# A change to a kernel

A Trainium2 kernel in raw Bass. Each change is traced through the code before it is run; then its result is given, and at the end why.

## The inputs

From the reference program:

~~~python
D_MODEL = 1024
BATCH = 1
SEQ = 512
DEPTH = 1
NSA_HEADS = 8
NSA_KV_GROUPS = 2
NSA_HPG = NSA_HEADS // NSA_KV_GROUPS
NSA_HEAD_DIM = 64
N_NSA_BRANCH = 3
CMP_LEN = 32
CMP_STRIDE = 16
CMP_HIDDEN = 128
SLC_LEN = 64
SLC_TOPK = 16
WINDOW = 512
Q_BLOCK = 128
FORCE_SCORE = 1.0e4
GLA_HEADS = 4
GLA_DK = 64
GLA_DV = 128
GLA_GATE_RANK = 16
GLA_GATE_TAU = 16.0
GLA_CHUNK = 64
ROPE_THETA = 500000.0
ROPE_DIM = NSA_HEAD_DIM // 4
D_FF = (8 * D_MODEL + 3 * 256 - 1) // (3 * 256) * 256
EPS = 1e-6
NEG_INF = -1e30
NSA_Q_COLS = NSA_HEADS * NSA_HEAD_DIM
NSA_KV_COLS = N_NSA_BRANCH * 2 * NSA_KV_GROUPS * NSA_HEAD_DIM
NSA_GATE_COLS = NSA_HEADS * N_NSA_BRANCH
GLA_QK_COLS = GLA_HEADS * GLA_DK
GLA_V_COLS = GLA_HEADS * GLA_DV
MERGE_COLS = 2 * D_MODEL
IN_COLS = NSA_Q_COLS + NSA_KV_COLS + NSA_GATE_COLS + 2 * GLA_QK_COLS + 2 * GLA_V_COLS + GLA_GATE_RANK + MERGE_COLS
DEPTH_2 = 4
N_MIXERS = 3
N_MLA_LAYERS = (DEPTH_2 + 2) // 3
N_SWA_LAYERS = (DEPTH_2 + 1) // 3
def setup_inputs(seed=0):
    out = dict(first_inputs(seed))
    for name, value in second_inputs(seed + 1).items():
        if name != "x":
            out[name + "_2"] = value
    return out
def setup_inputs(seed=0):
    import zlib
    import numpy as np
    out = dict(_drawn_inputs(seed))
    spreads = {}
    factors = {'norm_mix': 3.541,
     'cmp_pe_k': 8.0,
     'cmp_pe_v': 3.364,
     'gla_gate_b': 3.56,
     'gla_norm': 7.549,
     'norm_ffn': 4.023,
     'norm_final': 2.828,
     'mla_q_norm_2': 8.0,
     'mla_kv_norm_2': 8.0,
     'swa_sinks_2': 8.0}
    for name, (base, spread) in spreads.items():
        noise = np.random.default_rng([zlib.crc32(name.encode()), seed]).standard_normal(out[name].shape)
        drawn = base * np.exp(spread * noise) if base else spread * noise
        out[name] = jnp.asarray(drawn.astype(out[name].dtype))
    for name, factor in factors.items():
        out[name] = (out[name] * factor).astype(out[name].dtype)
    return out
~~~

## The kernel

This version passes the check below. Parts that the changes do not touch are left out, as marked.

~~~python
import numpy as np
import concourse.bass as bass
from concourse import mybir
from contextlib import ExitStack
F = mybir.dt.float32
R = mybir.dt.float32r
B16 = mybir.dt.bfloat16
I32 = mybir.dt.int32
ALU = mybir.AluOpType
ACT = mybir.ActivationFunctionType
AX = mybir.AxisListType
mult, add, sub = ALU.mult, ALU.add, ALU.subtract
T = 512
# ... lines 14 to 33 left out
def tile(i):
    return slice(128 * i, 128 * i + 128)
def half(h):
    return slice(64 * (h % 2), 64 * (h % 2) + 64)
# ... lines 38 to 50 left out
    def next(self, *key):
        self.n += self.by
        if key and not self.counted:
            self.values[key] = self.n
        return (self.sem, self.by)
    def now(self):
        return (self.sem, self.n)
    def at(self, *key):
        return (self.sem, self.values[key] if self.counted else self.values.get(key, 0))
# ... lines 60 to 62 left out
    def wait_ge(self, *events):
        for sem, value in events:
            if value > self.seen.get(sem.name, 0):
                self.raw.wait_ge(sem, value)
                self.seen[sem.name] = value
def paced_steps(n, jobs, slots, score, value, after=lambda p: [], gates=False):
# ... lines 69 to 88 left out
    for p in range(n):
# ... lines 90 to 104 left out
        if p + 2 < n:
            before(after(p + 2))
            fill(p)
    return steps + ([("out", n - 1)] if gates else [])
def program(nc, A, out):
    top = ExitStack()
    with top:
# ... lines 112 to 114 left out
        def alloc(cm, name, shape, dt=F, side="left"):
            names[name] = names.get(name, 0) + 1
            return cm.enter_context(nc.sbuf_tensor(f"{name}_{names[name]}", shape, dt, side=side))
        XT = (alloc(top, "XTh", [128, 8, T], R), alloc(top, "XTl", [128, 8, T], R))
        Wh = [alloc(top, "Wh", [128, PIECE], R) for i in range(W_SLOTS)]
        Wl = [alloc(top, "Wl", [128, PIECE], R) for i in range(W_SLOTS)]
# ... lines 121 to 125 left out
        PS = [top.enter_context(nc.psum_tensor(f"PS{i}", [128, 512], F)) for i in range(8)]
        IDN = CST[:, C_ID:C_ID + 128]
        x_in = A["x"].rearrange("o (i p) d -> p (o i) d", p=128)
        def attention(cm, depth=2):
            return [alloc(cm, "P", [128, 2, 1280]) for _ in range(depth)], alloc(cm, "PT", [128, 2, 1280]), alloc(cm, "sm", [128, 24])
        def splits(cm, name, shape, **k):
            return [alloc(cm, name + "hl"[i], shape, R, **k) for i in range(2)]
        with ExitStack() as cm:
            H0 = alloc(cm, "H", [128, 2, D])
            LR, GW2 = alloc(cm, "LR", [16, T]), alloc(cm, "W2", [16, 256])
            WARM, ONES, ROW = alloc(cm, "warm", [128, T], B16), alloc(cm, "ones", [128, 128]), alloc(cm, "row", [128, D])
        with ExitStack() as cm:
            OB, OA = splits(cm, "OB", [128, 4, T]), splits(cm, "OA", [128, 4, T])
            with ExitStack() as c1:
                QR, QT = alloc(c1, "QR", [128, 4, T]), alloc(c1, "QT", [128, 4, T])
                KV = alloc(c1, "KV", [128, NT, T])
                KS = [alloc(c1, "KS", [128, T]) for _ in range(2)]
# ... lines 143 to 145 left out
                with ExitStack() as c2:
                    def new(name, shape):
                        return alloc(c2, name, shape, side="right")
                    GQ, GK = new("GQ", [128, 2, T]), new("GK", [128, 2, T])
# ... lines 150 to 154 left out
                    GC, S, Z, EX, T1 = (new(n, [128, T])[:, :] for n in ("C", "S", "Z", "EX", "T1"))
# ... lines 156 to 160 left out
                    with ExitStack() as c3:
                        Q4 = alloc(c3, "qn", [128, NT, T])
# ... lines 163 to 169 left out
                CT = [alloc(c1, "CT", [32, T]) for _ in range(2)]
                cmp_sm = alloc(c1, "cs", [128, 24])
                NB = [alloc(c1, "nb", [128, T]) for _ in range(7)]
            with ExitStack() as c1:
                MT = splits(c1, "MT", [128, 8, T])
                MG = [alloc(c1, "sg", [128, T]) for _ in range(2)]
# ... lines 176 to 182 left out
        def GF(f):
            return NB[f][:, :] if f < 7 else GB[:, 1, 0:T]
        def split(x):
            return x.rearrange("p (h c) -> p h c", h=2)
        with ExitStack() as cm:
            FS = splits(cm, "FS", [128, 7, PAIRS, 256])
            HT = [t.rearrange("p f q t -> p (f q t)")[:, 0:4 * T].rearrange("p (f t) -> p f t", t=T) for t in FS]
            SG = [alloc(cm, "sg", [128, T]) for _ in range(2)]
            HF, SF = (alloc(cm, n, [128, 4, 256]) for n in ("hf", "sf"))
            WP, W13 = alloc(cm, "WP", [128, PAIRS, 2, D]), alloc(cm, "W13", [128, PAIRS, 2, T])
            W4 = alloc(cm, "W4", [128, PAIRS, T])
            H2 = WP[:, 0, :, :]
        with ExitStack() as cm:
            CQ, CK = splits(cm, "CQ", [128, 3, T]), splits(cm, "CK", [128, 2, T])
            m_GT = alloc(cm, "GT", [128, 8, T])
            m_QT, m_KT = alloc(cm, "QT", [128, T]), alloc(cm, "KT", [128, T])
            QRT, KRT = alloc(cm, "QRT", [128, 8, T]), alloc(cm, "KRT", [128, T])
            m_V = alloc(cm, "V", [128, NT, D])
# ... lines 201 to 205 left out
            with ExitStack() as c1:
                QRn = alloc(c1, "QRn", [128, NT, T])
                RT = alloc(c1, "RT", [128, 2, 16, 16])
            m_att = attention(cm)
        with ExitStack() as cm:
            s_QT, s_KT = alloc(cm, "QT", [128, 8, T]), alloc(cm, "KT", [128, 4, T])
            s_V, s_GT = alloc(cm, "V", [128, NT, 256]), alloc(cm, "GT", [128, 8, T])
            SB = [alloc(cm, "SB", [128, 2, T]) for _ in range(2)]
            s_P = [[alloc(cm, "P", [128, 2, T]) for _ in range(2)] for _ in range(2)]
            s_PT = [alloc(cm, "PT", [128, 7, 128]) for _ in range(2)]
# ... lines 216 to 222 stand in the diff
                FZ, FT, FC = (alloc(c1, n, [32, T]) for n in ("FZ", "FT", "FC"))
                FB, FP = alloc(c1, "FB", [32, 1]), alloc(c1, "FP", [32, T], B16)
            f_att = attention(cm)
        GT = {"mla0": m_GT, "swa": s_GT, "fox": f_GT, "mla1": m_GT}
        before = {"mix": "n0", "ffn": "mix", "mla0": "ffn", "swa": "mla0", "fox": "swa", "mla1": "fox"}
        rms = {"n0": H0, "mix": H1, "ffn": None}
        gla_steps = [("scan", 0)]
        beside = {0: ["gv0", "gv1", "gv2", "gv3", "q0", "q1", "q2", "q3", "qr kv0", "kv1"],
# ... lines 231 to 261 left out
        psum_full = signal("psum_full")
        scores_full, turned_full, values_full = signal("scores_full"), signal("turned_full"), signal("values_full")
        by_act, by_dve, by_pool = signal("by_act"), signal("by_dve"), signal("by_pool")
# ... lines 265 to 269 left out
        decay_in = [signal(f"decay_in{p}", 16) for p in range(8)]
        row_zero, row_in = signal("row_zero"), signal("row_in", 16)
        stored = [signal(f"stored{i}", 16) for i in range(NT)]
        signals = [*decay_in, row_zero, row_in, cst_in, *x_loaded, *x_again, *gain_in, *raw_in, *pair_in, weight_hi, weight_lo, weight_used, psum_full, scores_full,
                   turned_full, values_full, by_act, by_dve, by_pool, *gla_in, *cmp_in, mask_in, sink_in, bias_in, *norm_in, *stored]
        pieces, used, bank, due = [], {}, {}, {}
# ... lines 276 to 295 left out
        def tensor(raw):
# ... lines 297 to 304 left out
            def done(signal, *key):
                if not signal.counted:
                    due[signal, key] = min(count[0] + AHEAD + (key[:2] == ("swa", 1)) + 2 * (key == ("fu", 21)), len(used) + W_SLOTS)
# ... lines 308 to 335 left out
            def proj_T(key, src, rhs, ready, *readers):
                i, n, kts = columns(src)
                b = take(key)
                e.wait_ge(weight_lo.at(i), *free(b), *ready)
                for a in range(kts):
                    ins = mm3(PS[b][0:n, :], part(i, a, n), pair(rhs, ALL, a, ALL), a == 0, a == kts - 1)
                ins.then_inc(*done(psum_full, *key))
                used[i] = psum_full.now()
                give(b, *readers)
# ... lines 345 to 407 left out
            def turn_tile(s, i):
                H = rms.get(s)
                src = X[:, i, :] if H is None else H[:, i % 2, :]
                for c in range(2):
                    b = take(("xt", s, i, c))
                    e.wait_ge(by_dve.at("normed", s, i, c), *free(b), cst_in.at("all"))
# ... lines 414 to 447 left out
            def scores(s, p, products, ready):
                bs = {(u, i): take(("score", s, p, u, i)) for i in (1, 2, 3) for u in range(2)}
                places = {(u, i): (bs[u, HOST[i]], c0) for u, i, c0 in SCORES}
                for n, (operands, order) in enumerate(products):
                    last = {(u, HOST[i]): (u, i) for u, i in order} if n == len(products) - 1 else {}
                    for u, i in order:
                        b, c0 = places[u, i]
                        cols = 128 * (i + 1)
                        ends = last.get((u, HOST[i])) == (u, i)
                        e.wait_ge(*free(b), *ready)
                        ins = pe.matmul(PS[b][:, c0:c0 + cols], *operands(u, i, cols), start=n == 0 and i != 0, stop=ends)
                        if ends:
                            ins.then_inc(*done(scores_full, s, p, u, HOST[i]))
                for (u, i), b in bs.items():
                    give(b, (by_act, ("exp", s, p, u, LAST[i])))
            paired = [(u, i) for i in (1, 2, 0, 3) for u in range(2)]
# ... lines 464 to 488 left out
            e.wait_ge(by_dve.at("ones"), row_in.at("all"))
# ... lines 490 to 521 left out
            for nm, c in (("gq", 0), ("ga", 0), ("ga", 1), ("gk", 0), ("gq", 1), ("gk", 1)):
                if nm == "ga":
                    b = take(("ga", c))
                    e.wait_ge(*free(b), gla_in[0].at("all"), by_act.at("lr"))
# ... lines 526 to 536 left out
            def nsa_job(name):
# ... lines 538 to 559 left out
                elif name in ("ck", "cv"):
# ... lines 561 to 563 left out
                    e.wait_ge(cmp_in[j].at("all"), *free(b))
# ... lines 565 to 593 left out
                elif name == "co":
                    for j in range(2):
                        for g in range(2):
                            b = take(("co", j, g))
                            e.wait_ge(by_dve.at("hc", j, 1), cmp_in[j].at("all"), *free(b))
# ... lines 599 to 674 left out
            P, PT, _ = n_att
# ... lines 676 to 762 left out
            for c, (f0, n) in enumerate(CHUNKS):
                for f in range(f0, f0 + n):
                    if f >= 2:
# ... lines 766 to 771 left out
                        proj_T(("fg", f), wg[:, :, tile(f)], XT, [normed("mix", 3)], (by_act, ("fg", f)))
                        proj_T(("fu", f), wu[:, :, tile(f)], XT, [normed("mix", 3)], (by_dve, ("fu", f)))
# ... lines 774 to 777 left out
            def mla(li):
                s = f"mla{li}"
                x_ready = normed(before[s], 3)
                w = by_rows(A["mla_w_in_2"][li])
                P, PT, _ = m_att
                first_N(s, (s, "ca"), w[:, :, 0:336], 336, by_dve)
                proj_N((s, "cb"), cut(w[:, :, 336:672], 336), 336, XT, lambda t: [x_ready], by_dve)
# ... lines 785 to 793 left out
                def prep(x):
                    hs = (2 * x, 2 * x + 1)
                    proj_T((s, "pq", x), [(w_q[:, :, h, 0:64], 64 * j) for j, h in enumerate(hs)], CQ, c_ready, (by_act, (s, "pq", x)))
                    proj_T((s, "pk", x), [(w_kv[:, :, h, 0:64], 64 * j) for j, h in enumerate(hs)], CK, c_ready, (by_dve, (s, "pk", x)))
# ... lines 798 to 818 left out
                def nope(u, i, n):
                    return m_QT[half(u), tile(i)], m_KT[half(u), 0:n]
# ... lines 821 to 825 left out
                for kind, x in mla_steps:
# ... lines 827 to 830 left out
                    elif kind == "score":
                        scores(s, x, [(nope, paired), (turned_part(x), paired)], [by_act.at(s, "pq", x), by_dve.at(s, "pk", x), by_dve.at(s, "ckr"), by_act.at(s, "qt", 3), by_dve.at(s, "qt", 3)])
# ... lines 833 to 839 left out
                outproj(s, by_rows(A["mla_w_out_2"][li]), XT, lambda a: [by_dve.at(s, "out", a)], turned=li == 0)
            mla(0)
            s, x_ready = "swa", [normed("mla0", 3)]
            w = by_rows(A["swa_w_in_2"][0])
            first_T("swa", [((s, "k0"), w[:, :, 1024:1152], [(by_dve, (s, "k0"))])]
                    + [((s, f"q{f}"), w[:, :, tile(f)], [(by_act, (s, f"q{f}"))]) for f in range(3)])
            for kind, x in swa_steps:
                if kind == "job":
                    if x[0] == "g":
                        gate(s, int(x[1]), w[:, :, 1536:2560])
                    elif x[0] == "q":
                        proj_T((s, x), w[:, :, tile(int(x[1]))], XT, x_ready, (by_act, (s, x)))
                    elif x == "v":
                        proj_N((s, "v"), cut(w[:, :, 1280:1536], 256), 256, XT, lambda t: x_ready, by_dve)
                    else:
                        proj_T((s, x), w[:, :, 1152:1280], XT, x_ready, (by_dve, (s, x)))
                elif kind == "score":
                    for t in range(2):
                        bs = [take(("score", s, x, u, t)) for u in range(2)]
                        for i in (2 * t, 2 * t + 1):
                            lo = max(0, i - 1)
                            c0 = 256 * (i % 2)
                            for u, b in enumerate(bs):
                                e.wait_ge(*free(b), by_dve.at(s, f"k{x // 4}"), by_act.at(s, f"q{x}"))
                                ins = pe.matmul(PS[b][:, c0 + (128 if i == 0 else 0):c0 + 256], s_QT[half(u), x, tile(i)],
                                                s_KT[half(u), x // 2, 128 * lo:128 * i + 128], start=True, stop=True)
                                if i % 2:
                                    ins.then_inc(*done(scores_full, s, x, u, t))
# ... lines 868 to 877 left out
                elif kind == "value":
                    b = take((s, "o", x))
                    e.wait_ge(by_act.at("turned", s, x, 1, 0), by_dve.at("turned", s, x, 1, 1), *free(b), by_dve.at(s, "v", 3))
                    for i in range(NT):
                        js = [j for j in (i - 1, i) if j >= 0]
                        for j in js:
                            for u in range(2):
                                ins = pe.matmul(PS[b][half(u), tile(i)], s_V[:, j, 64 * (x // 2):64 * (x // 2) + 64],
                                                s_PT[u][:, BANDS.index((j, i)), :], start=j == js[0], stop=j == i)
                    ins.then_inc(*done(values_full, s, x))
                    give(b, (by_dve, (s, "o", x)))
            outproj(s, by_rows(A["swa_w_out_2"][0]), XT, lambda a: [by_dve.at("swa", "out", a)])
            s, x_ready = "fox", [normed("swa", 3)]
# ... lines 891 to 897 stand in the diff
                    decay_loads[count[0]] = f - (x == "q1")
# ... lines 899 to 905 stand in the diff
                    proj_N((s, "v", f), cut(w[:, :, 2048 + 512 * f:2560 + 512 * f], 512), 512, XT, lambda t: x_ready, by_dve)
            def decay_part(x):
                def operands(u, i, n):
                    r = 64 * (i in (0, 2)) + 32 * u
                    return CX[r:r + 6, x, 0, tile(i)], CX[r:r + 6, x, 1, 0:n]
                return operands
            fox_job("v0")
            for kind, x in fox_steps:
# ... lines 914 to 922 stand in the diff
                    b = take((s, "o", x))
                    e.wait_ge(by_dve.at(s, "v", x // 4, 3), *free(b))
                    values(s, x, PT, lambda u, j: f_V[:, j, 128 * x + 64 * u:128 * x + 64 * u + 64], PS[b], last=[])
                    give(b, (by_dve, (s, "o", x)))
            outproj(s, by_rows(A["fox_w_out_2"][0]), XT, lambda a: [by_dve.at("fox", "out", a)])
            mla(1)
        def scalar(raw):
# ... lines 930 to 932 left out
            def weights(signal, *key):
                rounded(due[signal, key])
            def rounded(n):
                while parts[0] < min(len(pieces), n):
# ... lines 937 to 941 left out
                    act.copy(Wh[i % W_SLOTS][:, 0:m], raw_of(i)[:, 0:m]).then_inc(*weight_hi.next(i))
                    parts[0] += 1
            def after(signal, *key):
                weights(signal, *key)
                e.wait_ge(signal.at(*key))
# ... lines 947 to 951 left out
            def square(s, i, c, ready):
# ... lines 953 to 956 left out
                elif i >= 2 and s != "ffn":
                    after(psum_full, "xt", s, i - 2, 1)
# ... lines 959 to 965 left out
            def turned_tile(s, i, wait=after):
                for c in range(2):
                    wait(psum_full, "xt", s, i, c)
                    ps = bank["xt", s, i, c][:, :].rearrange("p (j t) -> p j t", j=4)
                    act.copy(XT[0][:, 4 * c:4 * c + 4, tile(i)], ps).then_inc(*by_act.next("xt_hi", s, i, c))
# ... lines 971 to 973 left out
            def norm_tail(s):
                for i in range(NT):
                    st = ST[:, i, :]
                    after(psum_full, "y", s, i, 1)
# ... lines 978 to 993 left out
            def high(dst, src, *key):
                act.copy(dst, src).then_inc(*by_act.next(*key))
            def exps(s, p, Ps, sm):
                P = Ps[p % len(Ps)]
                for u, i, c0 in SCORES:
                    n = 128 * (i + 1)
                    if p >= len(Ps):
                        after(turned_full, s, p - len(Ps), 4)
                    weights(scores_full, s, p, u, HOST[i])
# ... lines 1003 to 1012 left out
            def turned(s, p, PT):
                for g in BY_ACT:
                    u = TURNS[g][0][0]
                    base, n = PLACE[TURNS[g][0][1]], 512
                    after(turned_full, s, p, g)
                    if p:
                        after(values_full, s, p - 1)
                    act.copy(PT[:, u, base:base + n], bank["turn", s, p, g][:, 0:n]).then_inc(*by_act.next("turned", s, p, g))
            def gate(s, f):
                after(psum_full, "g", s, f)
                act.activation(GT[s][:, f, :], bank["g", s, f][:, :], ACT.Tanh, scale=0.5).then_inc(*by_act.next("tanh", s, f))
            def gated(s, f):
                after(psum_full, "g", s, 7)
                weights(values_full, s, f)
                e.wait_ge(by_dve.at(s, "o", f))
                high(XT[0][:, f, :], GT[s][:, f, :], "out_hi", s, f)
# ... lines 1029 to 1036 left out
            e.wait_ge(row_zero.at("all"), by_dve.at("row"))
            act.dma_start(ROW[0:1, :], A["norm_mix"]).then_inc(*row_in.next("all"))
# ... lines 1039 to 1054 left out
            act.dma_start(GW2[:, :], A["gla_gate_w2"][0]).then_inc(*gla_in[0].next("all"))
            for c in range(2):
                act.dma_start(BC[:, c:c + 1], A["gla_gate_b"][0, tile(c)].rearrange("(p o) -> p o", o=1)).then_inc(*gla_in[1].next("all"))
            act.dma_start(GG[:, :], A["gla_norm"].broadcast_to([128, 128])).then_inc(*gla_in[2].next("all"))
            act.dma_start(MK[:, :, :], A["cst"][:, C_GLA:C_DIST].rearrange("p (m n) -> p m n", m=8)).then_inc(*gla_in[3].next("all"))
# ... lines 1060 to 1064 left out
            act.copy(LR[:, :], bank["lr",][32:48, :]).then_inc(*by_act.next("lr"))
# ... lines 1066 to 1068 left out
            for c in range(2):
                after(psum_full, "gq", c)
                act.mul(GQ[:, c, :], bank["gq", c][:, :], 0.125).then_inc(*by_act.next("gq", c))
                after(psum_full, "gk", c)
                act.copy(GK[:, c, :], bank["gk", c][:, :]).then_inc(*by_act.next("gk", c))
            for j, nm in enumerate("kv"):
                for g in range(2):
                    act.dma_start(PF[j][:, 64 * g:64 * g + 64], A[f"cmp_pe_{nm}"][0]).then_inc(*cmp_in[j].next("all"))
                act.dma_start(CW2[j][:, :], A[f"cmp_{nm}_w2"][0]).then_inc(*cmp_in[j].next("all"))
            act.dma_start(MC[:, :, :, :], A["cmask"].rearrange("p (u i n) -> p u i n", u=2, i=NT)).then_inc(*mask_in.next("all"))
            def nsa_job(name):
# ... lines 1080 to 1094 left out
                elif name in ("ck", "cv"):
# ... lines 1096 to 1098 left out
                    for u in range(2):
                        act.copy(KF8[64 * u:64 * u + 64, :, 35:67], bank["c", j][64:128, u:512:2].rearrange("p (q r) -> p r q", r=8)).then_inc(*by_act.next("c_in", j))
# ... lines 1101 to 1155 left out
            for kind, x in nsa_steps:
# ... lines 1157 to 1161 left out
                elif kind == "score":
                    a, c = x // 2, x % 2
                    if c == 0:
                        if a:
                            c_turn(a - 1)
                        weights(psum_full, "cmp", a)
# ... lines 1168 to 1174 left out
                elif kind == "value" and x % 2:
                    a = x // 2
                    after(values_full, "nsa", x)
# ... lines 1178 to 1185 left out
            for f in range(8):
                if f < 7:
                    tanhs(f + 1)
                weights(psum_full, "ua", f)
                e.wait_ge(by_dve.at("merged", f))
                act.mul(MT[0][:, f, :], MG[f % 2][:, :], 0.5).then_inc(*by_act.next("mt_hi", f))
                if f >= 4:
                    act.dma_start(X[:, f - 4, :], x_in[:, f - 4, :]).then_inc(*x_again[f - 4].next("all"))
# ... lines 1194 to 1198 left out
            for c, (f0, n) in enumerate(CHUNKS):
                for f in range(f0, f0 + n):
                    s, q = f % 2, (f - f0) // 2
                    after(psum_full, "fg", f)
# ... lines 1203 to 1205 left out
                    weights(psum_full, "fu", f)
# ... lines 1207 to 1217 left out
            def mla(li):
# ... lines 1219 to 1226 left out
                for i in range(NT):
                    for c0, n, j in ((0, 384, 0), (384, 256, 4)):
                        after(psum_full, s, "cb", i)
# ... lines 1230 to 1238 left out
                for i in range(NT):
                    after(psum_full, s, "ct", i)
# ... lines 1241 to 1243 left out
                after(psum_full, s, "ck1")
                high(CK[0][:, 1, :], bank[s, "ck1"][:, :], s, "ck1_hi")
                scale = 96.0 ** -0.5
                for i in range(NT):
                    after(psum_full, s, "qr", i)
                    act.mul(QRn[:, i, :], bank[s, "qr", i][:, :], scale).then_inc(*by_act.next(s, "qr", i))
                def prep(x):
                    after(psum_full, s, "pq", x)
                    if x:
                        after(scores_full, s, x - 1, 1, 3)
                    act.mul(m_QT[:, :], bank[s, "pq", x][:, :], scale).then_inc(*by_act.next(s, "pq", x))
# ... lines 1255 to 1257 left out
                for c in range(4):
                    after(psum_full, s, "qt", c)
                    for u in range(2):
                        high(QRT[half(u), 2 * c, :], bank[s, "qt", c][0:64, :], s, "qt", c)
# ... lines 1262 to 1276 left out
            mla(0)
            s = "swa"
            e.wait_ge(by_dve.at("normed", before[s], 3, 1))
            gains(s, A["ln_g_2"][1], A["ln_b_2"][1])
            new_stage(s)
            act.dma_start(SK[:, :], A["swa_sinks_2"].broadcast_to([128, 16])).then_inc(*sink_in.next("all"))
# ... lines 1283 to 1289 stand in the diff
                e.wait_ge(by_dve.at("max", s, x, u), sink_in.at("all"))
                for i in range(NT):
                    c = slice(256 * (i % 2), 256 * (i % 2) + 256)
                    act.activation(p[:, i // 2, c], SB[u][:, i // 2, c], ACT.Exp, bias=m[:, i:i + 1],
                                   accum_out=m[:, 4 + i:5 + i]).then_inc(*by_act.next())
                act.activation(m[:, 8:12], m[:, 0:4], ACT.Exp, bias=SK[:, 2 * x + u:2 * x + u + 1]).then_inc(*by_act.next("exp", s, x, u))
            for f in range(3):
                queries(s, f"q{f}", f)
            second = None
            for kind, x in swa_steps:
# ... lines 1300 to 1302 left out
                if kind == "job":
                    if x[0] == "g":
                        gate(s, int(x[1]))
                    elif x[0] == "q":
                        queries(s, x, int(x[1]))
# ... lines 1308 to 1310 left out
                elif kind == "score":
                    if x >= 2:
                        after(turned_full, s, x - 2, 1, 1)
                    banded(x, 0)
                    second = x
                elif kind == "turn":
                    for u in range(2):
                        after(turned_full, s, x, u, 0)
                        if x:
                            after(values_full, s, x - 1)
                        act.copy(s_PT[u][:, 0:4, :].rearrange("p a b -> p (a b)"), bank["turn", s, x, u, 0][:, 0:512]).then_inc(
# ... lines 1322 to 1325 left out
            norm_tail(s)
            s = "fox"
            P, PT, sm = f_att
            e.wait_ge(by_dve.at("normed", before[s], 3, 1))
            gains(s, A["ln_g_2"][2], A["ln_b_2"][2])
            new_stage(s)
# ... lines 1332 to 1344 stand in the diff
                    normalise(s, x, P, sm)
                elif kind == "turn":
                    turned(s, x, PT)
                elif kind == "out":
                    gated(s, x)
            logs()
            norm_tail(s)
            mla(1)
        def vector(raw):
# ... lines 1354 to 1412 left out
            def turned_tile(s, i):
                for c in range(2):
# ... lines 1415 to 1417 left out
                    ve.tensor_tensor(XT[1][:, cs, tile(i)], ps, XT[0][:, cs, tile(i)].bitcast(F), sub).then_inc(
                        *by_dve.next("xt", s, i, c))
            def residual(s, alpha, i, c, x_ready=None):
                cs = HALVES[c]
                e.wait_ge(psum_full.at("y", s, i, c), *([x_ready] if x_ready else []))
# ... lines 1423 to 1428 left out
            def norm_tail(s, alpha=ALPHA, x_ready=lambda i: None):
                for i in range(NT):
                    for c in range(1 if s == "mla1" and i >= 2 else 0, 2):
                        residual(s, alpha, i, c, x_ready(i))
# ... lines 1433 to 1436 left out
            def low(dst, src, hi, *key):
                ve.tensor_tensor(dst, src, hi.bitcast(F), sub).then_inc(*by_dve.next(*key))
            def copy(dst, src, *key):
                ve.tensor_copy(dst, src).then_inc(*by_dve.next(*key))
            def rope(x1, x2, o1, o2, cos, sin, t1, t2, *key):
# ... lines 1442 to 1447 left out
                ve.tensor_tensor(o1, o1, t1, sub).then_inc(*by_dve.next())
                ve.tensor_tensor(o2, o2, t2, add).then_inc(*by_dve.next(*key))
            def maxima(s, p, sm):
                for n, (u, i, c0) in enumerate(SCORES):
                    h = HOST[i]
                    if n == 0 or h != HOST[SCORES[n - 1][1]]:
                        for v in range(2):
                            e.wait_ge(scores_full.at(s, p, v, h))
# ... lines 1456 to 1507 left out
            e.wait_ge(cst_in.at("all"))
# ... lines 1509 to 1512 left out
            e.wait_ge(*[gla_in[j].at("all") for j in range(4)])
# ... lines 1514 to 1586 left out
            def differences(dp, li):
# ... lines 1588 to 1598 left out
                ve.tensor_tensor(e3[:, :, 0, :], middle, s3[:, :, 0, :], sub).then_inc(*by_dve.next())
                if m >= 64:
                    ve.tensor_copy(e3[:, :, 1, :], s3[:, :, 1, :]).then_inc(*by_dve.next("ex", dp, li))
                else:
                    ve.tensor_tensor(e3[:, :, 1, :], s3[:, :, 1, :], middle, sub).then_inc(*by_dve.next("ex", dp, li))
# ... lines 1604 to 1661 left out
            e.wait_ge(mask_in.at("all"))
# ... lines 1663 to 1707 left out
            for f in range(8):
# ... lines 1709 to 1717 left out
                ve.scalar_tensor_tensor(MT[1][:, f, :], ga, 0.5, MT[0][:, f, :].bitcast(F), mult, sub).then_inc(*by_dve.next("mt", f))
            norm_tail("mix", 1.0, lambda i: x_again[i].at("all"))
            turned_tile("mix", 3)
            for c, (f0, n) in enumerate(CHUNKS):
                for f in range(f0, f0 + n):
# ... lines 1723 to 1726 left out
                    if c == 3:
                        e.wait_ge(by_act.at("ht_hi", f))
                        low(HT[1][:, f - f0, :], hf, HT[0][:, f - f0, :], "ht", f)
                        continue
                    if s:
                        e.wait_ge(by_dve.now())
                        ve.tensor_tensor(SF[:, 0:2, :], HF[:, 0:4:3, :], HF[:, 1, :].unsqueeze(1).broadcast_to([128, 2, 256]), sub).then_inc(*by_dve.next())
                        e.wait_ge(by_dve.now())
                        ve.scalar_tensor_tensor(SF[:, 2, :], SF[:, 1, :], -1.0, HF[:, 0, :], mult, sub).then_inc(*by_dve.next())
                        e.wait_ge(by_dve.now())
                        ve.scalar_tensor_tensor(SF[:, 3, :], SF[:, 2, :], -1.0, HF[:, 2, :], mult, sub).then_inc(*by_dve.next("sf", c, q))
                        e.wait_ge(by_act.at("fs_hi", c, q))
                        low(FS[1][:, 0, q, :], HF[:, 0, :], FS[0][:, 0, q, :], "fs", c, q)
                        low(FS[1][:, 1:3, q, :], HF[:, 2:4, :], FS[0][:, 1:3, q, :], "fs", c, q)
                        low(FS[1][:, 3:7, q, :], SF[:, :, :], FS[0][:, 3:7, q, :], "fs", c, q)
                if c < 3:
                    for x in "ACEB":
                        for v in range(2):
                            e.wait_ge(psum_full.at("dn", c, x, v), by_dve.now())
                            if x in "AB":
# ... lines 1747 to 1750 left out
                                ve.tensor_tensor(y, y, bank["dn", c, x, v][:, :].unsqueeze(1).broadcast_to([128, 2, 512]), sub).then_inc(*by_dve.next("dn", c, x, v))
                            else:
                                y = X[:, v + 2, HALVES[1]]
                                ve.tensor_tensor(y, y, bank["dn", c, x, v][:, :], sub).then_inc(*by_dve.next("dn", c, x, v))
                    e.wait_ge(by_dve.now())
                    for x, i, h, op in (("A2", 0, 0, add), ("C2", 0, 1, sub), ("E2", 2, 0, add)):
# ... lines 1757 to 1762 left out
            def rows(s, key, dst, n):
                for i in range(NT):
                    e.wait_ge(psum_full.at(*key, i))
                    copy(dst(i), bank[(*key, i)][:, 0:n], *key, i)
            def mla(li):
# ... lines 1768 to 1795 left out
                for i in range(NT):
                    ps = bank[s, "ct", i][:, :].rearrange("p (j t) -> p j t", j=4)
                    e.wait_ge(by_act.at(s, "ck_hi", i))
                    low(CQ[1][:, :, tile(i)], ps[:, 0:3, :], CQ[0][:, :, tile(i)], s, "cq", i)
                    low(CK[1][:, 0, tile(i)], ps[:, 3, :], CK[0][:, 0, tile(i)], s, "ck", i)
                e.wait_ge(by_act.at(s, "ck1_hi"))
                low(CK[1][:, 1, :], bank[s, "ck1"][:, :], CK[0][:, 1, :], s, "ck1")
                e.wait_ge(psum_full.at(s, "ckr"))
                for n in range(4):
                    copy(KRT[32 * n:32 * n + 32, :], bank[s, "ckr"][0:32, :], s, "ckr")
# ... lines 1806 to 1811 left out
                def prep(x):
                    e.wait_ge(psum_full.at(s, "pk", x))
                    if x:
                        e.wait_ge(scores_full.at(s, x - 1, 1, 3))
                    copy(m_KT[:, :], bank[s, "pk", x][:, :], s, "pk", x)
# ... lines 1817 to 1819 left out
                for c in range(4):
                    e.wait_ge(psum_full.at(s, "qt", c))
                    for u in range(2):
                        copy(QRT[half(u), 2 * c + 1, :], bank[s, "qt", c][64:128, :], s, "qt", c)
# ... lines 1824 to 1837 left out
                        gated(s, x)
                norm_tail(s)
            mla(0)
            s = "swa"
            turned_tile(before[s], 3)
            for u in range(2):
# ... lines 1844 to 1855 stand in the diff
                for t in range(2):
                    b = bank["score", s, x, u, t]
                    e.wait_ge(scores_full.at(s, x, u, t), sink_in.at("all"))
                    if t == 0:
                        for c0, c1, d0 in ((128, 256, 128), (256, 512, 0)):
                            ve.scalar_tensor_tensor(B[:, 0, c0:c1], DIST[:, d0:d0 + c1 - c0], -slope, b[:, c0:c1],
# ... lines 1862 to 1869 left out
                e.wait_ge(by_dve.now(), sink_in.at("all"))
                ve.tensor_scalar(m[:, 0:4], m[:, 0:4], SK[:, 2 * x + u:2 * x + u + 1], -1.0, ALU.max, mult).then_inc(
                    *by_dve.next("max", s, x, u))
            keys(s, "k0", 0)
            second = None
            for kind, x in swa_steps:
# ... lines 1876 to 1878 left out
                if kind == "job":
                    if x[0] == "g":
                        gate(s, int(x[1]))
                    elif x == "k1":
                        keys(s, x, 1)
# ... lines 1884 to 1899 left out
                elif kind == "turn":
                    for u in range(2):
# ... lines 1902 to 1904 left out
                        copy(s_PT[u][:, 4:7, :].rearrange("p a b -> p (a b)"), bank["turn", s, x, u, 1][:, 0:384], "turned", s, x, u, 1)
# ... lines 1906 to 1913 left out
            e.wait_ge(psum_full.at(s, "f"), bias_in.at("all"))
# ... lines 1915 to 1920 left out
            for k in range(3):
                e.wait_ge(by_dve.now())
                ve.tensor_copy(FP[:, :], FZ[:, :]).then_inc(*by_dve.next())
                e.wait_ge(by_dve.now())
                for j in range(2):
                    ve.tensor_scalar(CB[32 * k:32 * k + 32, j, :], FP[:, :], CST[0:32, C_FOX + 2 * j:C_FOX + 2 * j + 1],
                                     CST[0:32, C_FOX + 2 * j + 1:C_FOX + 2 * j + 2], mult, add).then_inc(*by_dve.next(s, "cb"))
                if k < 2:
# ... lines 1929 to 1941 stand in the diff
            for kind, x in fox_steps:
                if kind == "job":
                    fox_job(x)
                elif kind == "score":
                    maxima(s, x, sm)
# ... lines 1947 to 1956 left out
        def gpsimd(raw):
# ... lines 1958 to 1969 left out
            raw.memset(ROW[:, HALVES[0]], 0.0).then_inc(*row_zero.next("all"))
            for i, (srcs, n) in enumerate(pieces):
# ... lines 1972 to 1977 left out
                for q in range(parts):
                    cs = slice(m * q // parts, m * (q + 1) // parts)
                    ins = raw.tensor_tensor(l[:, cs], r[:, cs], h[:, cs].bitcast(F), sub)
                ins.then_inc(*weight_lo.next(i))
        def sync(raw):
            e = Engine(raw)
            raw.dma_start(X[:, 0, HALVES[1]], x_in[:, 0, HALVES[1]]).then_inc(*x_loaded[0].next("first"))
            raw.dma_start(CST[:, :], A["cst"][:, 0:C_GLA]).then_inc(*cst_in.next("all"))
            for i, (srcs, n) in enumerate(pieces):
                if 1 <= i < NT:
                    raw.dma_start(X[:, i, :], x_in[:, i, :]).then_inc(*x_loaded[i].next("first"))
                if i in decay_loads:
                    p = decay_loads[i]
                    e.wait_ge(by_dve.at("fox", "cb"))
                    for g in range(4):
                        raw.dma_start(CX[32 * g:32 * g + 6, p, :, :], CB[2 * p + g % 2:96:16, :, :]).then_inc(*decay_in[p].next("all"))
# ... lines 1994 to 2011 left out
            for i in range(NT):
                for c in range(2):
                    e.wait_ge(by_dve.at("normed", "mla1", i, c))
                    raw.dma_start(o_v[:, i, HALVES[c]], X[:, i, HALVES[c]]).then_inc(*stored[i].next("all"))
            for i in range(NT):
                e.wait_ge(stored[i].at("all"))
# ... lines 2018 to 2056 left out
_OUT = (1, T, D)
# ... lines 2058 to 2075 left out
~~~

## The check

Each version is built for the chip and then run in the instruction-level simulator with its race detector on. The run must end, and the outputs must be finite and agree with the reference within bounds. A version can fail by a data race, a semaphore race, a deadlock, NaN or inf, wrong values, a read of memory that it has not written, or a refusal by the build. The simulator fills memory that was never written with NaN and refuses most reads of bytes that still belong to an earlier tile.

## Change 1, to the kernel above

~~~diff
--- before.py
+++ after.py
@@ -216,7 +216,8 @@
             s_sm = [alloc(cm, "sm", [128, 20]) for _ in range(2)]
             SK, DIST = alloc(cm, "SK", [128, 16]), alloc(cm, "DIST", [128, 256])
         with ExitStack() as cm:
-            f_QT, f_KT = alloc(cm, "QT", [128, 8, T]), alloc(cm, "KT", [128, 8, T])
+            f_Q, f_K = (alloc(cm, n, [128, 2, 2, T], R) for n in ("QQ", "KK"))
+            f_KL = alloc(cm, "KL", [128, 2, T], R)
             f_V, f_GT = alloc(cm, "V", [128, NT, D]), alloc(cm, "GT", [128, 8, T])
             CB, CX = alloc(cm, "CB", [96, 2, T], B16), alloc(cm, "CX", [128, 8, 2, T], B16)
             with ExitStack() as c1:
@@ -891,7 +892,8 @@
             w = by_rows(A["fox_w_in_2"][0])
             P, PT, _ = f_att
             first_T("fox", [((s, "f"), [(w[:, :, 3072:3088], 0), (w[:, :, 3072:3184], 16)], [(by_dve, (s, "f"))]),
-                            ((s, "q0"), w[:, :, 0:128], [(by_act, (s, "q0"))]), ((s, "k0"), w[:, :, 1024:1152], [(by_dve, (s, "k0"))])])
+                            ((s, "q0"), w[:, :, 0:128], [(by_act, (s, "q0")), (by_dve, (s, "q0"))]),
+                            ((s, "k0"), w[:, :, 1024:1152], [(by_dve, (s, "k0"))])])
             def fox_job(x):
                 f = int(x[1])
                 if x == "k1" or x[0] == "q":
@@ -899,7 +901,7 @@
                 if x[0] == "g":
                     gate(s, f, w[:, :, 3088:4112])
                 elif x[0] == "q":
-                    proj_T((s, x), w[:, :, tile(f)], XT, x_ready, (by_act, (s, x)))
+                    proj_T((s, x), w[:, :, tile(f)], XT, x_ready, (by_act, (s, x)), (by_dve, (s, x)))
                 elif x[0] == "k":
                     proj_T((s, x), w[:, :, 1024 + 128 * f:1152 + 128 * f], XT, x_ready, (by_dve, (s, x)))
                 else:
@@ -914,9 +916,10 @@
                 if kind == "job":
                     fox_job(x)
                 elif kind == "score":
-                    scores(s, x, [(lambda u, i, n: (f_QT[half(u), x, tile(i)], f_KT[half(u), x, 0:n]), paired),
+                    scores(s, x, [(lambda u, i, n: (f_Q[:, x % 2, u, tile(i)], f_K[:, x % 2, u, 0:n]), paired),
+                                  (lambda u, i, n: (f_Q[half(u), x % 2, u, tile(i)], f_KL[half(u), x % 2, 0:n]), paired),
                                   (decay_part(x), paired)],
-                           [by_act.at(s, f"q{x}"), by_dve.at(s, f"k{x}"), decay_in[x].at("all")])
+                           [by_act.at(s, f"q{x}"), by_act.at(s, f"k{x}"), by_dve.at(s, f"q{x}"), by_dve.at(s, f"k{x}"), decay_in[x].at("all")])
                 elif kind == "turn":
                     turn(s, x, P)
                 elif kind == "value":
@@ -1283,7 +1286,7 @@
             act.dma_start(DIST[:, :], A["cst"][:, C_DIST:C_END]).then_inc(*sink_in.next("all"))
             def queries(s, x, f):
                 after(psum_full, s, x)
-                act.mul((s_QT if s == "swa" else f_QT)[:, f, :], bank[s, x][:, :], 0.125).then_inc(*by_act.next(s, x))
+                act.mul(s_QT[:, f, :], bank[s, x][:, :], 0.125).then_inc(*by_act.next(s, x))
             def banded(x, u):
                 m, p = s_sm[u], s_P[x % 2][u]
                 weights(scores_full, s, x, u, 1)
@@ -1332,13 +1335,28 @@
             for j in range(2):
                 act.dma_start(FB[16 * j:16 * j + 16, :], A["fox_b_f_2"].rearrange("o h -> h o")).then_inc(*bias_in.next("all"))
             abs_log((s, "f"), FZ[:, :], FT[:, :])
-            queries(s, "q0", 0)
+            def halves(x):
+                f = int(x[1])
+                if x[0] == "q":
+                    if f >= 2:
+                        after(scores_full, s, f - 2, 1, 3)
+                    after(psum_full, s, x)
+                else:
+                    weights(psum_full, s, x)
+                    e.wait_ge(by_dve.at(s, x, "hi"))
+                for u in range(2):
+                    if x[0] == "q":
+                        act.mul(f_Q[half(u), f % 2, u, :], bank[s, x][half(u), :], 0.125).then_inc(*by_act.next(s, x))
+                    else:
+                        act.copy(f_K[half(1 - u), f % 2, u, :], f_K[half(u), f % 2, u, :].bitcast(F)).then_inc(*by_act.next(s, x))
+            halves("q0")
+            halves("k0")
             for kind, x in fox_steps:
                 if kind == "job":
                     if x[0] == "g":
                         gate(s, int(x[1]))
-                    elif x[0] == "q":
-                        queries(s, x, int(x[1]))
+                    elif x[0] in "qk":
+                        halves(x)
                 elif kind == "score":
                     exps(s, x, P, sm)
                 elif kind == "norm":
@@ -1844,12 +1862,9 @@
                 ve.memset(SB[u][:, 0, 0:128], -1e30).then_inc(*by_dve.next())
             def keys(s, x, f):
                 e.wait_ge(psum_full.at(s, x))
-                if s == "swa":
-                    for g in range(2):
-                        for u in range(2):
-                            copy(s_KT[half(u), 2 * f + g, :], bank[s, x][half(g), :], s, x)
-                else:
-                    copy(f_KT[:, f, :], bank[s, x][:, :], s, x)
+                for g in range(2):
+                    for u in range(2):
+                        copy(s_KT[half(u), 2 * f + g, :], bank[s, x][half(g), :], s, x)
             def biased(x, u):
                 B, m = SB[u], s_sm[u]
                 slope = 2.0 ** (-0.5 * (2 * x + u + 1))
@@ -1929,13 +1944,31 @@
                     ve.tensor_copy(FT[:, :], FP[:, :]).then_inc(*by_dve.next())
                     e.wait_ge(by_dve.now())
                     ve.tensor_tensor(FZ[:, :], FZ[:, :], FT[:, :], sub).then_inc(*by_dve.next())
-            keys(s, "k0", 0)
+            def halves(x):
+                f = int(x[1])
+                b = bank[s, x]
+                if x[0] == "q":
+                    e.wait_ge(by_act.at(s, x))
+                    for u in range(2):
+                        ve.scalar_tensor_tensor(f_Q[half(1 - u), f % 2, u, :], b[half(u), :], 0.125, f_Q[half(u), f % 2, u, :].bitcast(F),
+                                                mult, sub).then_inc(*by_dve.next(s, x))
+                else:
+                    e.wait_ge(psum_full.at(s, x))
+                    if f >= 2:
+                        e.wait_ge(scores_full.at(s, f - 2, 1, 3))
+                    for u in range(2):
+                        copy(f_K[half(u), f % 2, u, :], b[half(u), :], s, x, "hi")
+                    e.wait_ge(by_dve.now())
+                    for u in range(2):
+                        low(f_KL[half(u), f % 2, :], b[half(u), :], f_K[half(u), f % 2, u, :], s, x)
+            halves("q0")
+            halves("k0")
             def fox_job(x):
                 f = int(x[1])
                 if x[0] == "g":
                     gate(s, f)
-                elif x[0] == "k":
-                    keys(s, x, f)
+                elif x[0] in "qk":
+                    halves(x)
                 elif x[0] == "v":
                     rows(s, (s, "v", f), lambda i: f_V[:, i, 512 * f:512 * f + 512], 512)
             fox_job("v0")
~~~

### Trace

1. The hunks.
- Allocation: `f_QT`, `f_KT` ([128, 8, T] fp32) give way to `f_Q`, `f_K` ([128, 2, 2, T], R) and `f_KL` ([128, 2, T], R). A slot is picked by `f % 2`.
- TensorE `first_T` and `fox_job`: q banks gain the reader `(by_dve, (s, x))`. K banks keep `by_dve` only.
- TensorE scores: three products instead of two. The ready list gains `by_act` k and `by_dve` q.
- ScalarE `queries` and VectorE `keys`: the fox branches go.
- ScalarE `halves`: writes q hi, and copies k hi to the other partition half.
- VectorE `halves`: writes q lo, k hi and k lo.

2. Space. The old pair held 2 × 8 × 512 × 4 = 32768 bytes a partition. The new tiles hold 8192 + 8192 + 4096 = 20480, so the fox scope shrinks.

3. Layout and arithmetic, with x = 0, u = 0.
- `f_Q[0:64, 0, 0]` gets q hi of head 0 from `act.mul`. `f_Q[64:128, 0, 0]` gets `b*0.125 - hi`, the q lo.
- `f_K[0:64, 0, 0]` gets k hi from the VectorE `copy`. `act.copy` puts the same hi at `f_K[64:128, 0, 0]`.
- Product 1 contracts 128 partitions and gives qh·kh + ql·kh.
- Product 2 takes `f_Q[0:64, 0, 0]` with `f_KL[0:64, 0]` and gives qh·kl.
- For u = 1 the halves swap: hi at 64:128, lo at 0:64, and `f_KL[64:128]` holds the lo of head 1.

Only ql·kl is dropped. All 128 partitions of every (slot, u) are written before the first score, so no unwritten byte is read.

4. Accumulation flags. `start=n == 0 and i != 0` and `last` for `n == len(products) - 1` are written for any number of products. With order (1, 2, 0, 3), product 0 opens each bank and i = 0 overwrites columns whose bits were cleared. Products 1 and 2 add. The increment of `scores_full` sits on the decay product's matmul. The Trainium skill, TensorE: Matmul & The Clock Gate, states that matmuls start and end in program order, so `scores_full.at(s, x, 1, 3)` covers all reads of slot x % 2.

5. Row tiles and banks. Product 1 uses all rows. Product 2 uses rows 0:64 for u = 0 and 64:128 for u = 1, and these go to different banks `bs[u, HOST[i]]`. Can bank (u = 0) see two row tiles close together?
- Product 2 ends with (0, 3) on rows 0:64 and (1, 3) on rows 64:128.
- The decay product starts with (0, 1) at r = 0 and (1, 1) at r = 32, into the i = 1 banks, not the i = 3 banks.
- (0, 2) at r = 64 goes to the i = 2 bank, last written four matmuls earlier by rows 0:64.

The removed product had exactly these operand partitions in the same position, so this boundary is inherited. The new boundary is full rows followed by half rows. These overlap in rows, so they are not disjoint row tiles.

6. Q path, f = 0.
- ScalarE does `after(psum_full, s, "q0")` and two multiplies. The key `by_act (s, "q0")` is recorded twice, and `self.values[key] = self.n` keeps the second value.
- VectorE does `e.wait_ge(by_act.at(s, x))`, so its PSUM read follows both ScalarE reads of the bank, and its read of hi follows the write.
- The bank is freed only after both readers.

No bank conflict and no stale read arise here.

7. K path, f = 0.
- VectorE waits for `psum_full`, makes two copies with key `(s, x, "hi")`, then `e.wait_ge(by_dve.now())` before `low` reads `f_K`.
- ScalarE waits for `by_dve.at(s, x, "hi")`, the second copy. It reads `f_K[half(u)]` and writes `f_K[half(1 - u), f % 2, u]`.
- `low` reads `f_K[half(u), .., u]` and writes `f_KL`. These bytes are disjoint from ScalarE's writes.
- ScalarE never touches the k bank, so the single reader `by_dve (s, x)`, the last `low`, is enough.

8. Slot reuse, f = 2 over f = 0 and f = 7 over f = 5.
- Q hi: `after(scores_full, s, f - 2, 1, 3)`. Q lo follows through the `by_act` wait.
- K hi and `f_KL`: VectorE waits for `scores_full.at(s, f - 2, 1, 3)`. ScalarE's copy follows through the "hi" wait.
- ScalarE's earlier read of `f_K` slot 0 is covered because score 0 waited on `by_act.at(s, "k0")`.
- VectorE's earlier read of q hi is covered by `by_dve.at(s, "q0")` in the same ready list.

The write-after-read hazards close.

9. Deadlock? The new waits need score f − 2 to stand before job q_f or k_f in `fox_steps`, or at least not need anything queued behind those jobs. `paced_steps` prints `before(after(p + 2))` followed by `fill(p)` under `if p + 2 < n`. The placement of the score step (lines 69 to 104) and the fox job list are left out, so no cycle can be shown.

For the prologue, `halves("q0")` on VectorE sits after the `cb` loop. ScalarE's `halves("k0")` waits on VectorE's k0 copies. VectorE's chain needs `abs_log`, which ScalarE issues before `halves("q0")`. The order is ScalarE abs_log, q0; VectorE cb, q0, k0; ScalarE k0, with no cycle. The `weights(psum_full, s, x)` call reads `due`, which `proj_T` fills through `done`. `first_T` is left out.

10. First writes against older tenants. `f_Q` and `f_K` open the scope where `f_QT` and `f_KT` stood, but `f_V`, `f_GT`, `CB`, `CX`, FZ to FP and `f_att` all move down 12288 bytes.
- `f_K` and `f_KL` cover bytes 8192 to 20480, which were `s_QT` and `s_KT`.
- All first writes follow a fox `psum_full` or `by_dve.at("normed", before[s], 3, 1)`, both after the swa output projection.
- The `FB` DMA follows that ScalarE wait.

The swa readers have finished by then. The waits of mla1's first writes are left out.

11. Operand legality.
- `scalar_tensor_tensor`: in0 is PSUM `b[half(u)]` and in1 is SBUF `f_Q[half(u)]`. The scalar is an immediate. The Trainium skill, PSUM — Partial Sum Buffer, allows one PSUM tensor input.
- The Trainium skill, VectorE: DVE Perf Modes, says the back end compares the start partitions of SBUF inputs. There is one SBUF input here, and both inputs start at 64u.
- The output starts at the other half, 0 or 64, a quadrant boundary. `act.copy` also shifts by 64.
- All matmul operands of products 1 and 2 are R tiles, written as R by ScalarE or VectorE, with both operands starting on the same partition.
- One point stays open: float32r with K = 64 starting at partition 64 is new in the printed lines. The Trainium skill does not say whether that tile is refused. It does note that float32r matmuls force col_grp to all quadrants, which suits M = 128.

12. Weighing. No printed line yields a certain fault. Two things remain possible: a build refusal of the 64-row float32r matmul, and a deadlock if the unseen schedule places q_f ahead of score f − 2. The riskiest new access is the overwrite of slot `f % 2` while score f − 2 may still read it. It is closed by `after(scores_full, s, f - 2, 1, 3)` on ScalarE and `e.wait_ge(scores_full.at(s, f - 2, 1, 3))` on VectorE. The version is expected to pass.

Verdict before the run: it passes the check (chance of passing: 66 in 100).

### Result

The version passed the check. It also gave the right result on a Trainium2 chip.

## Why change 1 passed

A near version failed with a data race:

~~~text
PsumBankConflict: PSUM bank conflict (core 0): DVE READ(PS2) and the earlier Activation READ(PS2) both use PSUM bank 2, partitions 0-31, and nothing orders them: the earlier instruction is Activation instruction #939 and engine DVE is only synchronized with Activation instructions through #938.
Prior Instruction I-11906 : ACT TensorCopy wait:S[psum_full]>=376 out=[dt.float32r@KK_1_set+131072:[[2048, 64], [1, 512]]] in=[dt.float32@PS2_set:[[512, 64], [1, 512]]]  update:S[by_act]++1
Current Instruction I-15434 : DVE TensorCopy wait:S[psum_full]>=376 out=[dt.float32r@KK_1_set:[[2048, 64], [1, 512]]] in=[dt.float32@PS2_set:[[512, 64], [1, 512]]]  update:S[by_dve]++1
~~~

From that version to this one:

~~~diff
--- before.py
+++ after.py
@@ -894,5 +894,5 @@
             first_T("fox", [((s, "f"), [(w[:, :, 3072:3088], 0), (w[:, :, 3072:3184], 16)], [(by_dve, (s, "f"))]),
                             ((s, "q0"), w[:, :, 0:128], [(by_act, (s, "q0")), (by_dve, (s, "q0"))]),
-                            ((s, "k0"), w[:, :, 1024:1152], [(by_act, (s, "k0")), (by_dve, (s, "k0"))])])
+                            ((s, "k0"), w[:, :, 1024:1152], [(by_dve, (s, "k0"))])])
             def fox_job(x):
                 f = int(x[1])
@@ -904,5 +904,5 @@
                     proj_T((s, x), w[:, :, tile(f)], XT, x_ready, (by_act, (s, x)), (by_dve, (s, x)))
                 elif x[0] == "k":
-                    proj_T((s, x), w[:, :, 1024 + 128 * f:1152 + 128 * f], XT, x_ready, (by_act, (s, x)), (by_dve, (s, x)))
+                    proj_T((s, x), w[:, :, 1024 + 128 * f:1152 + 128 * f], XT, x_ready, (by_dve, (s, x)))
                 else:
                     proj_N((s, "v", f), cut(w[:, :, 2048 + 512 * f:2560 + 512 * f], 512), 512, XT, lambda t: x_ready, by_dve)
@@ -1338,12 +1338,16 @@
             def halves(x):
                 f = int(x[1])
-                if f >= 2:
-                    after(scores_full, s, f - 2, 1, 3)
-                after(psum_full, s, x)
+                if x[0] == "q":
+                    if f >= 2:
+                        after(scores_full, s, f - 2, 1, 3)
+                    after(psum_full, s, x)
+                else:
+                    weights(psum_full, s, x)
+                    e.wait_ge(by_dve.at(s, x, "hi"))
                 for u in range(2):
                     if x[0] == "q":
                         act.mul(f_Q[half(u), f % 2, u, :], bank[s, x][half(u), :], 0.125).then_inc(*by_act.next(s, x))
                     else:
-                        act.copy(f_K[half(1 - u), f % 2, u, :], bank[s, x][half(u), :]).then_inc(*by_act.next(s, x))
+                        act.copy(f_K[half(1 - u), f % 2, u, :], f_K[half(u), f % 2, u, :].bitcast(F)).then_inc(*by_act.next(s, x))
             halves("q0")
             halves("k0")
~~~

The fragile place is the two fox `halves` routines, where ScalarE and VectorE both need the data of one projection bank. The rule comes from the Trainium skill, PSUM — Partial Sum Buffer: two engines may not use the same bank and quadrant at once, even when both only read. The chip then raises a collision error and readers mostly get wrong data.

In the near version ScalarE ran `act.copy(f_K[half(1 - u), f % 2, u, :], bank[s, x][half(u), :])` after `after(psum_full, s, x)`, and VectorE copied the same half of that bank after its own `psum_full` wait. The message names this pair: I-11906 and I-15434 both wait only on `psum_full>=376` and read 64 partitions of PS2. The ScalarE output offset 131072 in `KK`, at 2048 elements a row, is partition 64, slot 0, u = 0, likely job "k0".

In this version ScalarE copies from SBUF, `f_K[half(u), f % 2, u, :].bitcast(F)`, behind `e.wait_ge(by_dve.at(s, x, "hi"))`, so only VectorE reads a k bank. That wait also carries VectorE's `scores_full.at(s, f - 2, 1, 3)` wait for slot reuse. Both engines still read the q banks, but VectorE's `e.wait_ge(by_act.at(s, x))` takes the second `act.mul` increment, which puts the reads in order.

The trace in hindsight. Steps 7 and 6 decided it: "ScalarE never touches the k bank", and VectorE's q read follows both ScalarE reads.

Step 5 is false in "last written four matmuls earlier". In `paired` order, counting from the first matmul of the `f_KL` product, the decay (0, 2) is matmul 11, and that bank was last written at matmul 5 or 3: six earlier if `HOST[0]` is 2, otherwise eight. Step 5 also closed on the boundary being inherited. Step 3 says too much in "every (slot, u) are written before the first score": score 0 waits only on the q0 and k0 writes of slot 0, and the printed waits show only that each slot is written before the score that reads it.

Steps 4 and 5 rested on the unprinted `HOST`, step 9 on the unprinted schedule and `first_T`, and step 10 on mla1's unprinted waits. The result settles both open doubts: the build accepted the 64-row float32r matmul, which also gave the right result on the chip, and the schedule did not deadlock.

To carry over. When a raw Bass change has ScalarE and VectorE both evacuate the same quadrant of one PSUM bank, check that one engine waits on the other's last read, or that one reads the other's SBUF copy behind a wait. A shared wait on the matmul's semaphore does not order the two reads.
